# A change to a kernel

A Trainium2 kernel in raw Bass. Each change is traced through the code before it is run; then its result is given, and at the end why.

## The inputs

From the reference program:

~~~python
D_MODEL = 1024
BATCH = 1
SEQ = 256
DEPTH = 1
DEC_BATCH = 8
DEC_SEQ = 1
PAST_LEN = 256
PAGE_SIZE = 128
H_A = 4
DK_A = 128
DV_A = 128
W_A = H_A * DV_A
HGRN_CHUNK = 64
H_B = 4
DK_B = 64
DV_B = 2 * DK_B
QK_B = H_B * 2 * DK_B
W_B = H_B * DV_B
Q_BLOCK = 128
NEG_INF = -1e30
N_EXPERTS = 32
TOP_K = 4
D_FF = D_MODEL
SWIGLU_LIMIT = 7.0
SWIGLU_ALPHA = 1.702
MOE_BLOCK = 128
EPS = 1e-6
IN_SPLITS = (W_A, 2 * W_A, 3 * W_A, 4 * W_A, 4 * W_A + QK_B, 4 * W_A + 2 * QK_B,
             4 * W_A + 2 * QK_B + W_B, 4 * W_A + 2 * QK_B + W_B + D_MODEL)
D_IN = 4 * W_A + 2 * QK_B + W_B + 2 * D_MODEL
kernel_name = 'hgrn2_diffattn_moe_decoder_step'
~~~

The reference program's inputs, by name, type and shape:

~~~text
x_prompt: float32 [1, 256, 1024]
x_sample: float32 [8, 1, 1024]
cache_k: float32 [1, 20, 128, 4, 128]
cache_v: float32 [1, 20, 128, 4, 128]
state_hgrn: float32 [1, 8, 4, 128, 128]
page_table: int32 [8, 2]
c_prompt: float32 [1, 1024]
c_sample: float32 [8, 1024]
w_mod: float32 [1, 1024, 6144]
b_mod: float32 [1, 6144]
g_pre_mix: float32 [1, 1024]
g_post_mix: float32 [1, 1024]
g_pre_ffn: float32 [1, 1024]
g_post_ffn: float32 [1, 1024]
w_in: float32 [1, 1024, 5632]
hgrn_lb: float32 [2, 512]
g_hgrn: float32 [1, 4, 128]
lam_q1: float32 [1, 64]
lam_k1: float32 [1, 64]
lam_q2: float32 [1, 64]
lam_k2: float32 [1, 64]
g_subln: float32 [1, 128]
w_proj_a: float32 [1, 512, 1024]
w_proj_b: float32 [1, 512, 1024]
w_out: float32 [1, 1024, 1024]
w_router: float32 [1, 1024, 32]
b_router: float32 [1, 32]
w_gate_up: float32 [1, 32, 1024, 2048]
b_gate_up: float32 [1, 32, 2048]
w_down: float32 [1, 32, 1024, 1024]
b_down: float32 [1, 32, 1024]
~~~

## The kernel

This version passes the check below. Parts that the changes do not touch are left out, as marked.

~~~python
import math
from contextlib import ExitStack
import numpy as np
import concourse.bass as bass
from concourse import mybir
F32 = mybir.dt.float32
BF16 = mybir.dt.bfloat16
I32 = mybir.dt.int32
U32 = mybir.dt.uint32
ALU = mybir.AluOpType
ACT = mybir.ActivationFunctionType
AX = mybir.AxisListType.X
P = 128
D = 1024
KC = D // P
TP = 256
NS = 8
T = TP + NS
# ... lines 19 to 21 left out
W = H * DV
CHUNK = 64
NHC = TP // CHUNK
# ... lines 25 to 27 left out
E = 32
TOPK = 4
M = 32
MAXB = E + T * TOPK // M + 1
LIMIT = 7.0
ALPHA = 1.702
SIG_MAX = 1.0 / (1.0 + math.exp(-ALPHA * LIMIT))
EPS = 1e-6
LAM_INIT = 0.2
NEG = -1e30
SLOT = 2048
UNIT = 4096
# ... lines 40 to 45 stand in the diff
                ("sbias", PAST + 1), ("pair", 32), ("selt", NS), ("maps", 2), ("lamc", 2)]
CONST = {}
_at = 0
for _n, _w in CONST_WIDTHS:
    CONST[_n] = (_at, _w)
    _at += _w
NCONST = _at
def constants():
# ... lines 54 to 71 left out
    put("scan", np.tile((np.arange(T) % CHUNK != 0) & (np.arange(T) < TP), (P, 1)))
# ... lines 73 to 91 left out
for _i, _u in enumerate(IN_ORDER):
# ... lines 93 to 98 left out
UNIT_AT = {u: n for n, u in enumerate(UNITS)}
# ... lines 100 to 106 left out
AUX = {n: i for i, n in enumerate(AUX_ORDER)}
PROJ_ORDER = [n for u in IN_ORDER for n in IN_NAMES[u]]
PROJ = {n: i for i, n in enumerate(PROJ_ORDER)}
NPROJ = len(PROJ_ORDER)
def build(nc, a, o):
    ctx = ExitStack()
    with ctx:
        def sb(name, shape, dt=F32):
            return ctx.enter_context(nc.sbuf_tensor(name, shape, dt))
        sems = {}
        def S(name):
            if name not in sems:
                sems[name] = ctx.enter_context(nc.semaphore(name))
            return sems[name]
        big = sb("big", [P, (NSLOT - 1) * UNIT])
        late = big[:, 0:8 * SLOT]
        ring = big[:, 8 * SLOT:12 * SLOT]
        low = {}
        at = 12 * SLOT
        for n, w in (("x", NCH * D), ("gates", 2 * KC * T), ("agT", H * T), ("va", 2 * W), ("vb", 2 * W), ("vas", W),
                     ("vbs", W), ("lamv", 256), ("cT", KC * 32), ("vrows", P), ("VTs", 72), ("VT", P)):
            low[n] = big[:, at:at + w]
            at += w
        assert at <= 9 * UNIT, at
# ... lines 131 to 140 left out
        cst = sb("cst", [P, NCONST])
        wide = sb("wide", [P, NCH * D])
        hTG = sb("hTG", [P, KC * T + 2 * D])
        hT = hTG[:, 0:KC * T].rearrange("p (k t) -> p k t", k=KC)
        mod = sb("mod", [P, 3, 512])
        gpost = sb("gpost", [P, 512])
        gpre = sb("gpre", [64, 512])
        G = hTG[:, KC * T:KC * T + 2 * D].rearrange("p (s n) -> p s n", s=2)
        att_even = sb("att", [P, 2, 384])
        tok = sb("tok", [P, W])
        biases = sb("biases", [96, 2 * D], BF16)
        sel = sb("sel", [96, E], BF16)
        zeros = sb("zeros", [96, P], BF16)
        small = sb("small", [P, 672])
        A1 = sb("A1", [P, KC, 9])
# ... lines 156 to 162 stand in the diff
        q_rows = nc.dram_tensor("q_rows", (NS, W), F32, kind="Internal").ap()
        g_rows = nc.dram_tensor("g_rows", (4, 9, D), F32, kind="Internal").ap()
        PB = [ctx.enter_context(nc.psum_tensor(f"PB{i}", [P, 512], F32)) for i in range(8)]
        def C(name, rows=P):
            at, w = CONST[name]
            return cst[0:rows, at:at + w]
# ... lines 169 to 171 left out
        AQ, FG, LN, GC, KK, KD, ET, OA, OB = (
# ... lines 173 to 190 left out
        eps = sb("eps", [P, 1])
# ... lines 192 to 204 left out
        Gf = hTG[:, KC * T:KC * T + 2 * D]
# ... lines 206 to 211 left out
        bias_f = gates[0:E, 0:3 * D]
        bias_t = gates[0:E, 3 * D:4 * D]
        wr = sb("wr", [P, KC, E])
        wrA = C("scan")[:, 0:KC * E].rearrange("p (k e) -> p k e", k=KC)
        br = sb("br", [P, E])
# ... lines 217 to 230 left out
        for n, w in (("ssq", 3), ("rs", 3), ("lb", 12), ("omlb", 4), ("lam", 8), ("egl", 16), ("nm", 16),
                     ("l", 16), ("r", 16), ("snm", 1), ("sl", 1), ("sr", 1), ("top", 24), ("idx", 24),
                     ("idf", 24), ("ge", 12), ("gs", 3), ("gr", 3), ("g", 12), ("grel", 12),
                     ("nb", 32), ("incl", 32), ("cmp", 32), ("first", NCH), ("y2", 6), ("vaT", 32), ("vbT", 32),
# ... lines 235 to 238 left out
        def sv(n, lo=0, hi=None, rows=P, r0=0):
            s, w = sm[n]
            return small[r0:rows, s + lo:s + (w if hi is None else hi)]
        mo = {}
# ... lines 243 to 245 left out
        mo["glu"], mo["lin"], mo["sig"] = (modf[0:64, i * 512:(i + 1) * 512] for i in range(3))
        act_rows = modf[:, 2 * 512:2 * 512 + 256]
        mo["y"] = tok[:, :]
        mo["y_part"] = cst[:, CONST["scan"][0] - 64:CONST["scan"][0] + 448]
        mo["eq"] = attf[:, 0:NCH * TOPK * M]
        mo["Pm"] = attf[:, 384:384 + NCH * M]
        mo["PgT"] = attf[:, 480:480 + T]
        b_down = [modf[:, 0:512], gpost[:, :]]
        gate_T = wr[:, :, :].rearrange("p k e -> p (k e)")[:, 0:NCH * E]
        mo["xT"] = cst[:, dead:dead + 256]
        mo["actT"] = cst[:, dead + 256:dead + 512]
# ... lines 257 to 260 left out
        place = mo["Pm"].rearrange("p (c e) -> p c e", c=NCH)
        ytile = cst[:, dead:dead + D]
        mo["eqG"] = cst[:, dead + 1088:dead + 1472]
        mo["Pg"] = cst[:, dead + 512:dead + 608]
        x1_last = modf[:, 0:D]
        squares = cst[:, dead:dead + 512]
        ffn_scale = [(0, 768, attf), (768, D, C("sbias")[:, 0:256])]
        ffn_shift = [(0, 512, tok[:, :]), (512, D, gpost[:, :])]
        ffn_scale_s = [(0, D, modf[0:NS, 0:D])]
        ffn_shift_s = [(0, 512, modf[0:NS, 1024:1536]), (512, D, gpre[0:NS, :])]
        def x1_of(c):
            return x1_last if c == 1 else x[:, c, :]
# ... lines 273 to 278 stand in the diff
        def acc(c, half):
            return acc_of[c, half][:, :]
        def unit_slot(n):
            if n % NSLOT == NSLOT - 1:
                return hTG[:, 0:UNIT]
            return big[:, (n % NSLOT) * UNIT:(n % NSLOT + 1) * UNIT]
        def unit_landed(n):
            return S(f"w{n % NSLOT}_landed"), 16 * (n // NSLOT + 1)
# ... lines 287 to 305 left out
        def _(sp):
            wmod = a["w_mod"][0].rearrange("(k p) n -> p k n", p=P)
            win = a["w_in"][0].rearrange("(k p) n -> p k n", p=P)
            def load_unit(n):
                e, u = n // NU, n % NU
                if u < 4:
                    src = a["w_gate_up"][0, e, u * 2 * P:(u + 1) * 2 * P, :].rearrange("(p r) n -> p (r n)", r=2)
                else:
                    src = a["w_down"][0, e, (u - 4) * 4 * P:(u - 3) * 4 * P, :].rearrange("(p r) n -> p (r n)", r=4)
                sp.dma_start(unit_slot(n), src).then_inc(unit_landed(n)[0], 16)
            def load_pa():
                w = a["w_proj_a"][0].rearrange("(h p) n -> p h n", p=P)
                sp.wait_ge(S("self_ready"), 1)
                sp.wait_ge(S("pd_ready"), H)
                sp.dma_start(pa_tile[0], w[:, :, 0:512]).then_inc(S("pa0_landed"), 16)
                sp.wait_ge(S("ms_ready"), 1)
                sp.dma_start(pa_tile[1], w[:, :, 512:1024]).then_inc(S("pa1_landed"), 16)
            for dst, src in ((vrows[VC:VC + 8, :], a["c_prompt"].rearrange("a (k p) -> (a k) p", p=P)),
                             (vrows[VC + 8:VC + 72, :], a["c_sample"].rearrange("a (k p) -> (a k) p", p=P)),
                             (ident, a["consts"][:, 0:P])):
                sp.dma_start(dst, src).then_inc(S("small_loaded"), 16)
            sp.dma_start(x[:, 0:2, :], a["x_prompt"][0].rearrange("(c p) d -> p c d", p=P)).then_inc(S("x_loaded"), 16)
            for n, u in enumerate(UNITS):
                if n >= 4:
                    sem, value = after_unit(n - 4)
                    sp.wait_ge(S(sem), value)
# ... lines 332 to 334 left out
                if u[0] == "mod":
                    src = wmod[:, u[2], u[1] * 2048:(u[1] + 1) * 2048]
                elif u[0] == "in":
                    src = win[:, :, u[1] * 512 + u[2] * 256:u[1] * 512 + (u[2] + 1) * 256]
                    dst = dst.rearrange("p (k n) -> p k n", k=KC)
                elif u[0] == "pb":
                    w = a["w_proj_b"][0].rearrange("(h p) n -> p h n", p=P)
                    src = w[:, :, u[1] * 512:(u[1] + 1) * 512]
                    dst = dst.rearrange("p (h n) -> p h n", h=H)
                else:
                    src = a["w_out"][0, u[1] * 256:(u[1] + 1) * 256, :].rearrange("(k p) n -> p k n", p=P)
                    dst = dst.rearrange("p (k n) -> p k n", k=2)
                sp.dma_start(dst, src).then_inc(S(f"piece{n % 4}_landed"), 16)
                if u == ("wo", 1):
                    sp.wait_ge(S("s0_ready"), H)
                    load_unit(0)
                    sp.wait_ge(S("out_stored"), 32)
                    sp.wait_ge(S("oa_gated"), 1)
                    load_unit(8)
            sp.wait_ge(S("merge_full"), 2 * KC)
            sp.wait_ge(S("st_stored"), 16)
            for h in range(2):
                sp.wait_ge(S(f"s0_{h}_stored"), 32)
            for n in range(1, 4):
                load_unit(n)
            sp.wait_ge(S("merge_free"), 2 * KC)
            load_unit(7)
            sp.wait_ge(S("wo_half_used"), 1)
            load_unit(4)
            sp.wait_ge(S("yo_full"), 4)
            load_unit(5)
            sp.wait_ge(S("x_spilled"), 32)
            sp.wait_ge(S("x1_half"), 2 * NCH)
            sp.wait_ge(S("aux_full"), AUX["xa1"] + 1)
            load_unit(6)
            sp.wait_ge(S("aux_full"), AUX["rt1"] + 1)
            load_unit(9)
            sp.wait_ge(S("tab_ready"), 1)
            for n in range(NSLOT, NLOAD):
                e, u = (n - NSLOT) // NU, (n - NSLOT) % NU
# ... lines 375 to 381 stand in the diff
            sp.dma_start(g2r[:, 0, :], bass.AP(g_rows.tensor, 9 * D, [[0, P], [1, D]])).then_inc(S("g2_loaded"), 16)
            for j in range(4):
                cols = slice(j * 256, (j + 1) * 256)
# ... lines 385 to 391 stand in the diff
        @block.gpsimd
        def _(pool):
            pool.dma_start(pgt[0:1, :], a["page_table"].rearrange("(a b) n -> a (b n)", a=1)).then_inc(S("pg_loaded"), 16)
            pool.memset(mod[:, :, :], 0.0).then_inc(S("zeroed"), 1)
            pool.wait_ge(S("zeroed"), 1)
            for j in range(4):
                src = bass.AP(a["b_mod"].tensor, j * 512, [[0, 9], [2048, 3], [1, 512]])
                pool.dma_start(mod[32 * j:32 * j + 9, :, :], src).then_inc(S("bmod_loaded"), 16)
            pool.wait_ge(S("hT_ready"), KC)
            for i, n in enumerate(("lam_q1", "lam_k1", "lam_q2", "lam_k2")):
                pool.dma_start(lamv[:, i, :], bass.AP(a[n].tensor, 0, [[0, P], [1, 64]])).then_inc(S("lam_loaded"), 16)
            pool.dma_start(bias_f[:, 0:2 * D], a["b_gate_up"][0]).then_inc(S("bias_loaded"), 16)
            for j in range(4):
                g = a["g_post_mix"] if j < 2 else a["g_post_ffn"]
                src = bass.AP(g.tensor, (j % 2) * 512, [[0, 32], [1, 512]])
                pool.dma_start(gpost[32 * j:32 * j + 32, :], src).then_inc(S("gpost_loaded"), 16)
            for j in range(2):
                src = bass.AP(a["g_pre_ffn"].tensor, j * 512, [[0, 32], [1, 512]])
                pool.dma_start(gpre[32 * j:32 * j + 32, :], src).then_inc(S("gpost_loaded"), 16)
# ... lines 411 to 415 left out
            def pages(b, dst, cache, sem):
                for g in range(NPG):
                    page = pool.value_load(pgt[0:1, b * NPG + g:b * NPG + g + 1], min_val=0,
                                           max_val=a["cache_k"].shape[1] - 1)
                    src = a[cache][0, bass.ds(page, 1), :, :, :].rearrange("a p h n -> p (a h n)")
                    pool.dma_start(dst[:, b % 2, g, :], src).then_inc(S(f"{sem}{b % 2}_loaded"), 16)
# ... lines 422 to 426 left out
            for b in range(NS):
# ... lines 428 to 430 left out
                src = bass.AP(q_rows.tensor, b * W, [[0, P], [1, W]])
                pool.dma_start(q_all[:, b, :], src).then_inc(S(f"k{b % 2}_loaded"), 16)
# ... lines 433 to 452 left out
            for which, (g, first) in enumerate(((1, 0), (2, 2), (1, 2), (2, 0))):
# ... lines 454 to 459 left out
            pool.dma_start(G[:, 0, :], bass.AP(g_rows.tensor, 0, [[0, P], [1, D]])).then_inc(S("g1_loaded"), 16)
# ... lines 461 to 466 left out
            for which, parts in ((2, ffn_shift), (3, ffn_scale)):
                for lo, hi, dst in parts:
                    pool.dma_start(dst, bass.AP(g_rows.tensor, which * 9 * D + lo, [[0, P], [1, hi - lo]])
                                   ).then_inc(S("ffn_loaded"), 16)
            pool.wait_ge(S("x1_ready"), 1)
            pool.dma_start(x_spill[TP:T, :], x[0:NS, 2, :]).then_inc(S("x_spilled"), 16)
# ... lines 473 to 475 left out
            pool.dma_start(x_spill[P:TP, :], x1_last).then_inc(S("last_spilled"), 16)
# ... lines 477 to 479 left out
            for lo, hi, row in ffn_shift:
                pool.tensor_tensor(xn[:, 1, lo:hi], xn[:, 1, lo:hi], row, ALU.add).then_inc(S("h2_ready"), 1)
            pool.wait_ge(S("h2_ready"), NCH + 2)
            pool.wait_ge(S("aux_full"), AUX["xb1"] + 1)
            pool.wait_ge(S("last_spilled"), 16)
            for j in range(4):
# ... lines 486 to 494 stand in the diff
                if AUX[name] >= 3:
                    pe.wait_ge(S("aux_free"), AUX[name] - 2)
                return aux(name)
            def full(mm):
                mm.then_inc(S("aux_full"), 1)
            def unit(*key):
                n = UNIT_AT[key]
                pe.wait_ge(S(f"piece{n % 4}_landed"), 16 * (n // 4 + 1))
# ... lines 503 to 519 left out
            def mods_after(u, half):
                for _ in range(MODS_AFTER[2 * IN_ORDER.index(u) + half]):
# ... lines 522 to 533 left out
            def in_T(u, *between):
                for j, name in enumerate(IN_NAMES[u]):
# ... lines 536 to 548 left out
            def in_tok(u, *between):
                names = IN_NAMES[u]
                banks = [proj_bank(n) for n in names]
                for half in range(2):
                    w = unit("in", u, half)
# ... lines 554 to 565 left out
                    mm.then_inc(S("proj_full" if half else "tok_half"), 1)
# ... lines 567 to 611 left out
            def rows_from(name, src, cols, n):
                bank = begin(name)
                pe.wait_ge(S("proj_free"), PROJ["bq3" if src is QT else "bk3"] + 1)
# ... lines 615 to 745 left out
            def branch(name, src, first):
                for s in range(KC):
# ... lines 748 to 751 left out
                    else:
                        pe.wait_ge(S(f"pa{s // 4}_landed"), 16)
# ... lines 754 to 833 left out
            def down_biases():
                pe.wait_ge(S("bdown_loaded"), 16 * 8)
                pe.wait_ge(S("gate_T_ready"), 1)
                for c in range(2):
                    for half in range(2):
                        for j in range(4):
                            rows = slice(32 * j, 32 * j + 32)
                            pe.matmul(acc(c, half)[rows, :], gate_T[rows, c * E:(c + 1) * E], b_down[half][rows, :],
                                      start=False, stop=False, tile_position=(32 * j, 32 * j))
                for j in range(4):
                    rows = slice(32 * j, 32 * j + 32)
                    pe.matmul(ACC2[rows, 0:256], gate_T[rows, 2 * E:3 * E],
                              b_down[j // 2][rows, (j % 2) * 256:(j % 2 + 1) * 256],
                              start=False, stop=False, tile_position=(32 * j, 32 * j))
            def groups(row):
                return row.rearrange("p (t u h j c) -> p t j h u c", t=2, u=2, h=2, j=2)
            def gather():
                for c in range(NCH):
                    for j in range(4):
                        by_row = xn[:, c, :].rearrange("t (u g i r) -> t g u r i", u=4, g=4, r=2)[:, j]
                        mm = pe.matmul(MISC[32 * j:32 * j + 32, 0:256], mo["Pm"][:, c * M:(c + 1) * M],
                                       by_row, start=(c == 0), stop=(c == NCH - 1))
                mm.then_inc(S("gathered"), 1)
            def scatter_prompt(last, chunks=(0, 1)):
                for c in chunks:
                    for half in range(2):
                        rows = slice(64 * half + 32 * c, 64 * half + 32 * c + 32)
                        mm = pe.matmul(acc(c, half), mo["PgT"][rows, c * P:(c + 1) * P], mo["y"][rows, :],
                                       start=False, stop=last, tile_position=(64 * half + 32 * c, 0))
                return mm
            def scatter_samples(last):
                for j in range(4):
                    rows = slice(32 * j, 32 * j + 32)
                    mm = pe.matmul(ACC2[32 * j:32 * j + NS, 0:256], mo["PgT"][rows, TP:T],
                                   mo["y"][rows, (j % 2) * 256:(j % 2 + 1) * 256], start=False, stop=last,
                                   tile_position=(32 * j, 32 * j))
                mm.then_inc(S("scattered"), 1)
            def gates_T():
                for c in range(NCH):
                    n = rows_of[c]
                    for j in range(4):
                        mm = pe.matmul(GU[32 * j:32 * j + 32, c * P:c * P + n], mo["Pg"][0:n, c * M:(c + 1) * M],
                                       ident[0:n, 0:n], start=True, stop=True, tile_position=(0, 32 * j))
                mm.then_inc(S("gates_turned"), 1)
            def gate_up(e, b):
# ... lines 879 to 883 left out
                    for u in range(4):
                        pe.wait_ge(*unit_landed(e * NU + u))
                        w = unit_slot(e * NU + u)
                        for r in range(2):
                            for j in range(4):
                                mm = pe.matmul(GU[32 * j:32 * j + 32, :], mo["xT"][:, (2 * u + r) * M:(2 * u + r + 1) * M],
                                               groups(w[:, r * 2 * D:(r + 1) * 2 * D])[:, j // 2, j % 2],
                                               start=False, stop=(u == 3 and r == 1))
                        mm.then_inc(S("w_used"), 1)
            def rest(e, b):
                    pe.wait_ge(S("P_ready"), b + 2)
                    pe.wait_ge(S("y_ready"), b + 1)
                    gather()
                    scatter_prompt(False)
                    scatter_samples(False)
                    pe.wait_ge(S("pg_ready"), b + 1)
                    pe.wait_ge(S("gu_free"), b + 1)
                    pe.wait_ge(S("sig_ready"), b + 1)
# ... lines 902 to 910 stand in the diff
                                               w[:, r * D + half * 512:r * D + (half + 1) * 512],
                                               start=(u == 0 and r < 2), stop=(u == 1 and r >= 2))
                        mm.then_inc(S("w_used"), 1)
            pe.wait_ge(S("P_ready"), 1)
            pe.wait_ge(S("h2_ready"), NCH + 2)
            gather()
            pe.wait_ge(S("aux_free"), AUX["rt1"] + 1)
            zero(ACC2, 256)
# ... lines 919 to 922 left out
            for e in range(E):
                if e == 2:
                    down_biases()
                if e == 0:
                    with pe.Fori(0, blocks_of_first) as b:
                        gate_up(e, b)
                        pe.wait_ge(S("tab_ready"), 1)
                        pe.reg_load(blocks_of_first, tab[0:1, 1:2])
                        rest(e, b)
                    continue
                first = pe.value_load(tab[0:1, e:e + 1], min_val=0, max_val=MAXB)
                last = pe.value_load(tab[0:1, e + 1:e + 2], min_val=1, max_val=MAXB)
                with pe.Fori(first, last) as b:
# ... lines 936 to 946 stand in the diff
            mm.then_inc(S("samples_summed"), 1)
        @block.scalar
        def _(act):
            chain = {}
            def do(ins, sem="act_link"):
                chain[sem] = chain.get(sem, 0) + 1
                ins.then_inc(S(sem), 1)
                act.wait_ge(S(sem), chain[sem])
            for dst, src in ((vrows[VG1:VG1 + 8, :], a["g_pre_mix"].rearrange("a (k p) -> (a k) p", p=P)),
# ... lines 956 to 959 left out
                act.dma_start(dst, src).then_inc(S("small_loaded"), 16)
# ... lines 961 to 965 left out
            for c in range(NCH):
                n = rows_of[c]
                do(act.activation(hTf[0:n, 0:D], x[0:n, c, :], ACT.Square,
                                  accum_out=sv("ssq", c, c + 1, n)))
            do(act.activation(sv("rs"), sv("ssq"), ACT.Sqrt, scale=1.0 / D, bias=eps[:, :]), "rms_ready")
            act.wait_ge(S("vt_ready"), 2)
            do(act.activation(sv("lb", 4, 12), sv("lb", 4, 12), ACT.Exp), "lbe_ready")
            for k in range(KC):
# ... lines 974 to 976 left out
                act.nop().then_inc(S("aux_free"), 1)
# ... lines 978 to 983 left out
            def prompt_exp(h, m):
                i = 2 * h + m
                act.wait_ge(S("s_ready"), i + 1)
                for q, (lo, hi) in enumerate(((0, P), (P, 3 * P))):
                    c = 2 * i + q
                    s = att[h % 2][:, m, lo:hi]
                    do(act.activation(s, s, ACT.Exp, bias=sv("nm", c, c + 1), accum_out=sv("l", c, c + 1)), "p_ready")
# ... lines 991 to 1005 left out
            act.dma_start(o[3][0, 0].rearrange("(c p) h n -> p c (h n)", p=P), vb[:, :, :]).then_inc(S("out_stored"), 16)
# ... lines 1007 to 1015 left out
            act.dma_start(o[6][0, :, 0].rearrange("b h n -> b (h n)"), vbs[:, :]).then_inc(S("out_stored"), 16)
# ... lines 1017 to 1057 left out
            for i in range(3):
# ... lines 1059 to 1061 left out
                act.nop().then_inc(S("aux_free"), 1)
            do(act.activation(RAf, RAf, ACT.Exp, scale=-0.5), "hrms_ready")
            def y_square(c, i):
                n = rows_of[c]
                if c == 2:
                    act.wait_ge(S("aux_full"), AUX[f"ys{i}"] + 1)
                    src = aux(f"ys{i}")
                else:
                    act.wait_ge(S("yo_full"), 2 * c + i + 1)
                    src = PB[2 * c + i]
                do(act.activation(squares[0:n, :], src[0:n, :], ACT.Square,
                                  accum_out=sv("y2", 2 * c + i, 2 * c + i + 1, n)), "squares_ready")
            def x1T_copy(c, i, name):
# ... lines 1075 to 1077 left out
                act.nop().then_inc(S("aux_free"), 1)
            act.wait_ge(S("rows_stored"), 144)
            for step, c in enumerate(CHUNKS):
# ... lines 1081 to 1088 left out
                do(act.activation(sv("rs", c, c + 1, n), sv("rs", c, c + 1, n), ACT.Sqrt, scale=1.0 / D,
                                  bias=eps[0:n, :]), "roots_ready")
                for i in range(2):
                    act.wait_ge(S("x1_half"), 2 * step + i + 1)
                    cols = slice(i * 512, (i + 1) * 512)
                    do(act.activation(squares[0:n, :], x1_of(c)[0:n, cols], ACT.Square,
                                      accum_out=sv("s2", 2 * c + i, 2 * c + i + 1, n)), "squares_ready")
# ... lines 1096 to 1100 left out
                do(act.activation(sv("rs2", c, c + 1, n), sv("rs2", c, c + 1, n), ACT.Sqrt, scale=1.0 / D,
                                  bias=eps[0:n, :]), "roots_ready")
            for step, c in enumerate(CHUNKS):
                n = rows_of[c]
                act.wait_ge(S("top_ready"), step + 1)
                do(act.activation(sv("ge", 4 * c, 4 * c + 4, n), sv("top", 8 * c, 8 * c + 4, n), ACT.Exp,
                                  bias=sv("gr", c, c + 1, n), accum_out=sv("gs", c, c + 1, n)), "ge_ready")
            act.wait_ge(S("last_spilled"), 16)
            act.wait_ge(S("tab_ready"), 1)
            nblocks = act.value_load(tab[0:1, E:E + 1], min_val=1, max_val=MAXB)
            with act.Fori(0, nblocks) as b:
                act.wait_ge(S("w_used"), b * NU + 4)
                act.activation(mo["sig"], GU[0:64, :], ACT.Sigmoid, scale=ALPHA).then_inc(S("sig_ready"), 1)
                act.wait_ge(S("gates_turned"), b + 2)
                act.activation(mo["PgT"], GU[:, 0:T], ACT.Copy).then_inc(S("pgT_ready"), 1)
                act.wait_ge(S("w_used"), b * NU + NU)
                act.wait_ge(S("y_ready"), b + 1)
# ... lines 1118 to 1139 stand in the diff
            act.wait_ge(S("out_stored"), 16 * 4)
            act.wait_ge(S("samples_stored"), 16 * 4)
            act.wait_ge(S("tok_stored"), 16 * 3)
            act.wait_ge(S("st_stored"), 16)
            for h in range(2):
                act.wait_ge(S(f"s0_{h}_stored"), 32)
        @block.vector
        def _(dve):
            chain = {}
            def do(ins, sem="dve_link"):
                chain[sem] = chain.get(sem, 0) + 1
                ins.then_inc(S(sem), 1)
                dve.wait_ge(S(sem), chain[sem])
# ... lines 1153 to 1155 left out
            def ts(out, in_, s1, s2, op0, op1=None, sem="dve_link"):
                do(dve.tensor_scalar(out, in_, s1, s2, op0, op1) if op1 is not None
                   else dve.tensor_scalar(out, in_, s1, None, op0), sem)
            def tt(out, x0, x1, op, sem="dve_link"):
                do(dve.tensor_tensor(out, x0, x1, op), sem)
            def stt(out, x0, s, x1, op0, op1, sem="dve_link"):
                do(dve.scalar_tensor_tensor(out, x0, s, x1, op0, op1), sem)
            def copy(out, in_, sem="dve_link"):
# ... lines 1164 to 1169 left out
            dve.nop().then_inc(S("aux_free"), 1)
            dve.nop().then_inc(S("vt_ready"), 1)
# ... lines 1172 to 1175 left out
            dve.nop().then_inc(S("vt_ready"), 1)
# ... lines 1177 to 1180 left out
            do(dve.reciprocal(sv("rs"), sv("rs")))
            for c in range(NCH):
                n = rows_of[c]
                ts(xn[0:n, c, :], x[0:n, c, :], sv("rs", c, c + 1, n), None, ALU.mult)
            dve.nop().then_inc(S("xn_ready"), 1)
            def mod_rows(g):
# ... lines 1187 to 1199 left out
                dve.nop().then_inc(S("mod_free"), 1)
            def scale_cols(A, b4, kind, gains):
                src = b4.rearrange("p (q j r) -> p j q r", q=4, j=4)[:, 2 * kind:2 * kind + 2, :, 0:9]
# ... lines 1203 to 1205 left out
            def shift_cols(SH, b4, kind):
                src = b4.rearrange("p (q j r) -> p j q r", q=4, j=4)[:, 2 * kind:2 * kind + 2, :, 0:9]
                for j in range(2):
                    copy(SH[:, 4 * j:4 * j + 4, :], src[:, j])
            def free():
                dve.nop().then_inc(S("aux_free"), 1)
# ... lines 1212 to 1219 left out
            for k in range(KC):
                ts(hT[:, k, 0:TP], hT[:, k, 0:TP], A1[:, k, 0:1], SH1[:, k, 0:1], ALU.mult, ALU.add, sem="hT_ready")
# ... lines 1222 to 1230 left out
            dve.nop().then_inc(S("lam_dots"), 1)
            dve.wait_ge(S("bias_loaded"), 16)
            ts(bias_f[:, D:2 * D], bias_f[:, D:2 * D], 1.0, None, ALU.add)
            for i in range(2):
                cols = slice(i * D, (i + 1) * D)
# ... lines 1236 to 1240 left out
            def rows_out(name, dst, ready=None):
                copy(dst, bank(name)[0:dst.shape[0], 0:dst.shape[1]])
                free()
                if ready:
                    dve.nop().then_inc(S(ready), 1)
            def query(b):
# ... lines 1247 to 1251 left out
                dve.nop().then_inc(S("k_used"), 1)
            def biased(h, m):
# ... lines 1254 to 1261 left out
                dve.nop().then_inc(S("s_ready"), 1)
            def difference(h):
# ... lines 1264 to 1267 left out
                for q, (lo, hi) in enumerate(((0, P), (P, 3 * P))):
                    r0, r1 = sv("r", 4 * h + q, 4 * h + q + 1), sv("r", 4 * h + 2 + q, 4 * h + 3 + q)
                    ts(s[:, 0, lo:hi], s[:, 0, lo:hi], r0, None, ALU.mult)
                    stt(pr(h)[:, lo:hi], s[:, 1, lo:hi], r1, s[:, 0, lo:hi], ALU.mult, ALU.add)
                dve.nop().then_inc(S("pd_ready"), 1)
# ... lines 1273 to 1312 left out
            dve.nop().then_inc(S("f_ready"), 1)
# ... lines 1314 to 1319 left out
            dve.nop().then_inc(S("gc_ready"), 1)
            probs(1)
            for h in range(H):
                last = GC[:, h, CHUNK - 1:TP:CHUNK].unsqueeze(2).to_broadcast([P, NHC, CHUNK])
                tt(LN[:, h, 0:TP].rearrange("p (c t) -> p c t", c=NHC), last,
                   GC[:, h, 0:TP].rearrange("p (c t) -> p c t", c=NHC), ALU.subtract)
            dve.nop().then_inc(S("gd_ready"), 1)
# ... lines 1327 to 1330 left out
            dve.nop().then_inc(S("hg_qk"), 1)
# ... lines 1332 to 1337 left out
            dve.nop().then_inc(S("self_ready"), 1)
# ... lines 1339 to 1342 left out
            dve.nop().then_inc(S("ss_ready"), 1)
            dve.wait_ge(S("egl_ready"), 1)
            tt(LN[:, :, 0:TP], LN[:, :, 0:TP], KK[:, :, 0:TP], ALU.mult)
            dve.nop().then_inc(S("hg_k2"), 1)
# ... lines 1347 to 1356 left out
            dve.nop().then_inc(S("pair_ready"), 1)
# ... lines 1358 to 1383 left out
            def sample_state(h):
# ... lines 1385 to 1392 left out
                dve.nop().then_inc(S("s0_ready"), 1)
            def head_sum(branch, msf):
                for i in range(3):
                    cols = slice(i * 352, (i + 1) * 352)
                    ts(msf[:, cols], bank(f"n{branch}{i}")[:, 0:352], 1.0 / DV, None, ALU.mult)
                    free()
                dve.nop().then_inc(S("ms_ready"), 1)
            def head_norm(branch, OT, ms, msf):
# ... lines 1401 to 1406 left out
                dve.nop().then_inc(S("oF_ready"), 1)
# ... lines 1408 to 1417 left out
            dve.nop().then_inc(S("state_ready"), 1)
# ... lines 1419 to 1433 left out
            dve.nop().then_inc(S("ob_ready"), 1)
# ... lines 1435 to 1450 left out
            dve.nop().then_inc(S("oa_ready"), 1)
# ... lines 1452 to 1461 left out
            dve.nop().then_inc(S("oa_gated"), 1)
# ... lines 1463 to 1474 left out
            def y_gain(c, i):
# ... lines 1476 to 1478 left out
                cols = slice(i * 512, (i + 1) * 512)
                src = bank(f"ys{i}") if c == 2 else PB[2 * c + i]
# ... lines 1481 to 1488 left out
            def residual(c):
# ... lines 1490 to 1492 left out
                for i in range(2):
                    cols = slice(i * 512, (i + 1) * 512)
                    stt(x1_of(c)[0:n, cols], xn[0:n, c, cols], sv("rs", c, c + 1, n), x[0:n, c, cols], ALU.mult, ALU.add,
                        "x1_half")
                dve.nop().then_inc(S("x1_ready"), 1)
# ... lines 1498 to 1506 left out
            def h2_rows(c):
# ... lines 1508 to 1513 left out
                dve.nop().then_inc(S("h2_ready"), 1)
# ... lines 1515 to 1530 left out
            def top_less(c):
                n = rows_of[c]
                ts(sv("gr", c, c + 1, n), sv("top", 8 * c, 8 * c + 1, n), -1.0, None, ALU.mult, sem="top_ready")
# ... lines 1534 to 1547 left out
            tt(hT[:, :, TP:T], bank("xs")[:, 0:KC * NS].rearrange("p (k b) -> p k b", k=KC), A2[:, :, 1:9], ALU.mult)
            dve.nop().then_inc(S("xsT_ready"), 1)
# ... lines 1550 to 1564 left out
            for lo, hi, row in ffn_scale:
                stt(xn[:, 1, lo:hi], x1_last[:, lo:hi], sv("rs2", 1, 2), row, ALU.mult, ALU.mult)
            dve.nop().then_inc(S("h2_ready"), 1)
# ... lines 1568 to 1570 left out
            eq3 = mo["eq"].rearrange("p (g m) -> p g m", m=M)
            g3 = sv("grel").unsqueeze(2).to_broadcast([P, NCH * TOPK, M])
            ge3 = sv("ge").unsqueeze(2).to_broadcast([P, NCH * TOPK, M])
            eq_sum = mo["eq"].rearrange("p (c k m) -> p c m k", c=NCH, k=TOPK)
            P3 = mo["Pm"].rearrange("p (c m) -> p c m", c=NCH)
            eqG3 = mo["eqG"].rearrange("p (g m) -> p g m", m=M)
            eqG_sum = mo["eqG"].rearrange("p (c k m) -> p c m k", c=NCH, k=TOPK)
            Pg3 = mo["Pg"].rearrange("p (c m) -> p c m", c=NCH)
            pos = bank("pos")[:, 0:NCH * E].rearrange("p (c e) -> p c e", c=NCH)
            stt(sv("first"), pos[:, :, 0], 1.0, mask[:, :, 0], ALU.add, ALU.mult)
            do(dve.scalar_tensor_tensor(P3, C("iota_slot").unsqueeze(1).to_broadcast([P, NCH, M]), 1.0,
                                        sv("first").unsqueeze(2).to_broadcast([P, NCH, M]), ALU.add, ALU.is_equal), "P_ready")
            over = mo["eq"][:, 0:9 * E].rearrange("p (e s) -> p e s", e=E)
            dve.wait_ge(S("totals_full"), 1)
            tt(over, GU[:, 0:E].unsqueeze(2).to_broadcast([P, E, 9]),
               C("steps").unsqueeze(1).to_broadcast([P, E, 9]), ALU.is_gt, "totals_read")
            do(dve.memset(mo["PgT"], 0.0), "pgT_ready")
            dve.wait_ge(S("gathered"), 1)
            dve.transpose(mo["xT"], MISC[:, 0:256]).then_inc(S("xT_ready"), 1)
            do(dve.tensor_reduce(sv("nb"), over, AX, ALU.add))
# ... lines 1591 to 1596 stand in the diff
            top_less(1)
            do(dve.memset(mo["y"], 0.0), "y_ready")
            dve.nop().then_inc(S("gates_turned"), 1)
            tt(sv("cmp"), sv("incl"), sv("nb"), ALU.subtract)
            stt(place, sv("cmp").unsqueeze(1).to_broadcast([P, NCH, E]), float(M), pos, ALU.mult, ALU.add)
            free()
# ... lines 1603 to 1607 left out
            for step, c in enumerate(CHUNKS):
                n = rows_of[c]
                dve.wait_ge(S("ge_ready"), step + 1)
                do(dve.reciprocal(sv("gs", c, c + 1, n), sv("gs", c, c + 1, n)))
                ts(sv("ge", 4 * c, 4 * c + 4, n), sv("ge", 4 * c, 4 * c + 4, n), sv("gs", c, c + 1, n), None, ALU.mult)
                pick = picked[:, c, :, :]
                tt(pick[0:n], onehot[0:n, c, :, :], sv("ge", 4 * c, 4 * c + 4, n).unsqueeze(2).to_broadcast([n, TOPK, E]), ALU.mult)
                do(dve.tensor_reduce(lg[0:n, c, :], pick[0:n].rearrange("p k e -> p e k"), AX, ALU.add))
            do(dve.transpose(gate_T, lg.rearrange("p c e -> p (c e)")))
            for j in range(1, 4):
                copy(gate_T[32 * j:32 * j + 32, 2 * E:3 * E], gate_T[0:32, 2 * E:3 * E])
# ... lines 1619 to 1625 stand in the diff
                dve.wait_ge(S("grel_moved"), b + 1)
                dve.tensor_tensor(eq3, iota, g3, ALU.is_equal).then_inc(S("eq_ready"), 1)
                dve.wait_ge(S("eq_ready"), b + 1)
                dve.wait_ge(S("gathered"), b + 1)
                dve.tensor_reduce(P3, eq_sum, AX, ALU.add).then_inc(S("P_ready"), 1)
                dve.wait_ge(S("gates_turned"), b + 1)
                dve.tensor_reduce(Pg3, eqG_sum, AX, ALU.add).then_inc(S("pg_ready"), 1)
                dve.wait_ge(S("w_used"), b * NU + 4)
                dve.tensor_scalar(mo["lin"], GU[64:128, :], 1.0 + LIMIT, 1.0 - LIMIT, ALU.min, ALU.max
                                  ).then_inc(S("lin_ready"), 1)
                dve.wait_ge(S("lin_ready"), b + 1)
                dve.wait_ge(S("sig_ready"), b + 1)
                dve.scalar_tensor_tensor(mo["lin"], GU[0:64, :], LIMIT, mo["lin"], ALU.min, ALU.mult
                                         ).then_inc(S("gu_free"), 1)
                dve.wait_ge(S("gu_free"), b + 1)
                for h in range(2):
                    cols = slice(h * 256, (h + 1) * 256)
                    mm = dve.scalar_tensor_tensor(act_rows[64 * h:64 * h + 64, :], mo["sig"][:, cols], SIG_MAX,
                                                  mo["lin"][:, cols], ALU.min, ALU.mult)
                mm.then_inc(S("act_ready"), 1)
                dve.wait_ge(S("act_ready"), b + 1)
                dve.transpose(mo["actT"].rearrange("p (k m) -> p k m", m=M),
# ... lines 1648 to 1679 stand in the diff
        "w_router", "b_router", "w_gate_up", "b_gate_up", "w_down", "b_down"]
_OUTS = [(1, TP, D), (NS, 1, D), (1, 1, TP, H, DV), (1, 1, TP, H, DV), (1, 1, H, P, DV),
         (1, NS, 1, H, DV), (1, NS, 1, H, DV), (1, NS, H, P, DV)]
def kernel(**inputs):
    import concourse.bacc as bacc
    from concourse.bass_utils import run_bass_kernel_spmd
# ... lines 1686 to 1692 left out
    outs = [nc.dram_tensor(f"out_{i}", s, F32, kind="ExternalOutput").ap() for i, s in enumerate(_OUTS)]
# ... lines 1694 to 1696 left out
~~~

## The check

Each version is built for the chip and then run in the instruction-level simulator with its race detector on. The run must end, and the outputs must be finite and agree with the reference within bounds. A version can fail by a data race, a semaphore race, a deadlock, NaN or inf, wrong values, a read of memory that it has not written, or a refusal by the build. The simulator fills memory that was never written with NaN and refuses most reads of bytes that still belong to an earlier tile.

## Change 1, to the kernel above

~~~diff
--- before.py
+++ after.py
@@ -40,6 +40,7 @@
 NSLOT = 10
 NU = 6
 NLOAD = E * NU
+LAST_ROWS = [(0, 2), (2, 3), (3, 4)]
 D_IN = 5632
 CONST_WIDTHS = [("ident", 128), ("ones", 128), ("tri", 128), ("iota_slot", M), ("iota_e", E), ("onehot_e", E),
                 ("steps", 9), ("slot", 1), ("causal", 128), ("bias", H * 384), ("scan", T),
@@ -156,7 +157,7 @@
         SH1 = sb("SH1", [P, KC, 9])
         A2 = sb("A2", [P, KC, 9])
         SH2 = sb("SH2", [P, KC, 9])
-        tab = sb("tab", [1, E + 1], I32)
+        tab = sb("tab", [1, E + 2], I32)
         used_tab = sb("used_tab", [1, E], I32)
         pgt = sb("pgt", [1, NS * NPG], I32)
         x_spill = nc.dram_tensor("x_spill", (T, D), F32, kind="Internal").ap()
@@ -273,6 +274,7 @@
         x1r = big[:, 3 * UNIT:3 * UNIT + NCH * D].rearrange("p (c d) -> p c d", c=NCH)
         g2r = big[:, 4 * UNIT:4 * UNIT + 2 * D].rearrange("p (s d) -> p s d", s=2)
         outr = big[:, 5 * UNIT:5 * UNIT + NCH * D].rearrange("p (c d) -> p c d", c=NCH)
+        out_sq = big[:, 2 * UNIT:2 * UNIT + 512]
         acc_of = {(0, 0): PB[0], (0, 1): PB[1], (1, 0): PB[2], (1, 1): PB[3]}
         GU = PB[4]
         DN, MISC, ACC2 = (PB[5 + ((AUX["pos"] + 1) + i) % 3] for i in range(3))
@@ -375,7 +377,13 @@
                 if n == NSLOT or u == 0:
                     before = sp.value_load(used_tab[0:1, e:e + 1], min_val=0, max_val=NU * MAXB)
                 sp.wait_ge(S("w_used"), before + (u + 1))
-                load_unit(n)
+                if n < NLOAD - 1:
+                    load_unit(n)
+                else:
+                    src = a["w_down"][0, E - 1, 4 * P:8 * P, :].rearrange("(p r) n -> p (r n)", r=4)
+                    for i, (r0, r1) in enumerate(LAST_ROWS):
+                        cols = slice(r0 * D, r1 * D)
+                        sp.dma_start(unit_slot(n)[:, cols], src[:, cols]).then_inc(S(f"last{i}_landed"), 16)
             before = sp.value_load(used_tab[0:1, E - 2:E - 1], min_val=0, max_val=NU * MAXB)
             sp.wait_ge(S("w_used"), before + NU)
             sp.dma_start(x1r[:, 0:2, :], x_spill[0:TP, :].rearrange("(c p) d -> p c d", p=P)).then_inc(S("x1_back"), 16)
@@ -385,7 +393,7 @@
                 sp.dma_start(x1r[32 * j:32 * j + NS, 2, 0:256], x_spill[TP:T, cols]).then_inc(S("x1_back"), 16)
                 sp.dma_start(g2r[32 * j:32 * j + NS, 1, 0:256], g_rows[1, 1:9, cols]).then_inc(S("g2_loaded"), 16)
             for j in range(2):
-                sp.wait_ge(S("final_ready"), 2)
+                sp.wait_ge(S("samples_ready"), 1)
                 sp.dma_start(o[1][:, 0, j * 256:(j + 1) * 256], outr[32 * j:32 * j + NS, 2, 0:256]
                              ).then_inc(S("samples_stored"), 16)
             sp.wait_ge(S("samples_stored"), 64)
@@ -486,9 +494,6 @@
                 for half in range(2):
                     pool.dma_start(b_down[half][32 * j:32 * j + 32, :], a["b_down"][0, :, half * 512:(half + 1) * 512]
                                    ).then_inc(S("bdown_loaded"), 16)
-            pool.wait_ge(S("x1_back"), 80)
-            pool.wait_ge(S("scaled"), 1)
-            pool.tensor_tensor(outr[:, 0, :], outr[:, 0, :], x1r[:, 0, :], ALU.add).then_inc(S("first_ready"), 1)
         @block.tensor
         def _(pe):
             def begin(name):
@@ -902,9 +907,15 @@
                     gates_T()
                     pe.wait_ge(S("actT_ready"), b + 1)
                     for u in range(2):
-                        pe.wait_ge(*unit_landed(e * NU + 4 + u))
+                        in_pieces = e * NU + 4 + u == NLOAD - 1
+                        if not in_pieces:
+                            pe.wait_ge(*unit_landed(e * NU + 4 + u))
                         w = unit_slot(e * NU + 4 + u)
                         for r in range(4):
+                            if in_pieces:
+                                for i, (r0, _r1) in enumerate(LAST_ROWS):
+                                    if r == r0:
+                                        pe.wait_ge(S(f"last{i}_landed"), 16)
                             for half in range(2):
                                 j = 2 * half + r % 2
                                 mm = pe.matmul(DN[32 * j:32 * j + 32, :], mo["actT"][:, (4 * u + r) * M:(4 * u + r + 1) * M],
@@ -936,11 +947,21 @@
                     gate_up(e, b)
                     rest(e, b)
             nblocks = pe.value_load(tab[0:1, E:E + 1], min_val=1, max_val=MAXB)
-            pe.wait_ge(S("y_ready"), nblocks + 1)
             pe.wait_ge(S("pgT_ready"), nblocks + 1)
+            pe.wait_ge(S("y_copied"), nblocks)
             pe.matmul(GU[0:32, 0:P], C("onehot_e"), ident, start=True, stop=True)
-            scatter_samples(True)
-            scatter_prompt(True).then_inc(S("scattered"), 1)
+            for j in range(4):
+                rows = slice(64 * (j // 2), 64 * (j // 2) + 64)
+                mm = pe.matmul(ACC2[32 * j:32 * j + NS, 0:256], mo["PgT"][rows, TP:T],
+                               mo["y_part"][rows, (j % 2) * 256:(j % 2 + 1) * 256], start=False, stop=True,
+                               tile_position=(64 * (j // 2), 32 * j))
+            mm.then_inc(S("scattered"), 1)
+            for c in range(2):
+                for half in range(2):
+                    rows = slice(64 * half, 64 * half + 64)
+                    mm = pe.matmul(acc(c, half), mo["PgT"][rows, c * P:(c + 1) * P], mo["y_part"][rows, :],
+                                   start=False, stop=True, tile_position=(64 * half, 0))
+                mm.then_inc(S("scattered"), 1)
             pe.wait_ge(S("m2_ready"), 1)
             for j in range(4):
                 mm = pe.matmul(GU[32 * j:32 * j + 32, 0:1], C("onehot_e"), sv("y2", 4, 5), start=True, stop=True)
@@ -1118,22 +1139,26 @@
                 act.activation(mo["y_part"], DN[:, :], ACT.Copy).then_inc(S("y_copied"), 1)
             do(act.activation(sv("sl"), eps[:, :], ACT.Sqrt))
             act.wait_ge(S("scattered"), nblocks + 1)
-            do(act.activation(outr[:, 2, 0:256], ACC2[:, 0:256], ACT.Square, accum_out=sv("y2", 4, 5)), "m2_ready")
-            act.wait_ge(S("scattered"), nblocks + 2)
+            do(act.activation(out_sq[:, 0:256], ACC2[:, 0:256], ACT.Square, accum_out=sv("y2", 4, 5)), "m2_ready")
             for c in range(2):
+                act.wait_ge(S("scattered"), nblocks + 2 + c)
                 for half in range(2):
-                    do(act.activation(outr[:, c, half * 512:(half + 1) * 512], acc(c, half), ACT.Square,
+                    if half:
+                        act.wait_ge(S("gain_read"), 2 * c + 2)
+                    do(act.activation(out_sq, acc(c, half), ACT.Square,
                                       accum_out=sv("y2", 2 * c + half, 2 * c + half + 1)), "m2_ready")
+            def root(c):
                 act.wait_ge(S("m2_summed"), c + 1)
                 do(act.activation(sv("rs", c, c + 1), sv("ssq", c, c + 1), ACT.Sqrt, scale=1.0 / D,
                                   bias=eps[:, :]), "mrms_ready")
+            root(0)
             act.wait_ge(S("samples_summed"), 1)
             do(act.activation(sv("rs", 2, 3), GU[:, 0:1], ACT.Sqrt, scale=1.0 / D, bias=eps[:, :]), "mrms_ready")
-            act.wait_ge(S("first_ready"), 1)
-            act.dma_start(o[0][0, 0:P, :], outr[:, 0, :]).then_inc(S("out_stored"), 16)
-            act.wait_ge(S("final_ready"), 1)
-            act.dma_start(o[0][0, P:TP, :], outr[:, 1, :]).then_inc(S("out_stored"), 16)
-            act.wait_ge(S("final_ready"), 2)
+            root(1)
+            for c in range(2):
+                act.wait_ge(S("final_ready"), c + 1)
+                act.dma_start(o[0][0, c * P:(c + 1) * P, :], outr[:, c, :]).then_inc(S("out_stored"), 16)
+            act.wait_ge(S("samples_ready"), 1)
             for j in range(2, 4):
                 act.dma_start(o[1][:, 0, j * 256:(j + 1) * 256], outr[32 * j:32 * j + NS, 2, 0:256]
                               ).then_inc(S("samples_stored"), 16)
@@ -1591,6 +1616,7 @@
             do(dve.tensor_tensor_scan(sv("incl"), C("ones")[:, 0:E], sv("nb"), 0.0, ALU.mult, ALU.add))
             do(dve.memset(tab[0:1, :], 0))
             copy(tab[0:1, 1:E + 1], sv("incl", rows=1))
+            ts(tab[0:1, E + 1:E + 2], sv("incl", E - 1, E, rows=1), -1.0, None, ALU.add)
             ts(used_tab[0:1, :], sv("incl", rows=1), -1.0, float(NU), ALU.add, ALU.mult)
             dve.nop().then_inc(S("tab_ready"), 1)
             top_less(0)
@@ -1619,7 +1645,8 @@
             dve.nop().then_inc(S("gate_T_ready"), 1)
             dve.wait_ge(S("last_spilled"), 16)
             nblocks = dve.value_load(tab[0:1, E:E + 1], min_val=1, max_val=MAXB)
-            with dve.Fori(0, nblocks) as b:
+            before_last = dve.value_load(tab[0:1, E + 1:E + 2], min_val=1, max_val=MAXB)
+            def expert_block(b):
                 dve.tensor_tensor(eqG3, eq3, ge3, ALU.mult).then_inc(S("eqG_ready"), 1)
                 dve.tensor_scalar(sv("grel"), sv("grel"), float(-M), None, ALU.add).then_inc(S("grel_moved"), 1)
                 dve.wait_ge(S("eqG_ready"), b + 1)
@@ -1648,32 +1675,41 @@
                               act_rows.rearrange("p (u i r) -> p u r i", u=2, r=4)).then_inc(S("actT_ready"), 1)
                 dve.wait_ge(S("gathered"), b + 2)
                 dve.transpose(mo["xT"], MISC[:, 0:256]).then_inc(S("xT_ready"), 1)
+            with dve.Fori(0, before_last) as b:
+                expert_block(b)
                 dve.wait_ge(S("y_copied"), b + 1)
                 for j in range(4):
                     rows, other = slice(32 * j, 32 * j + 32), slice(32 * (j ^ 1), 32 * (j ^ 1) + 32)
                     mm = dve.tensor_tensor(mo["y"][rows, :], DN[rows, :], mo["y_part"][other, :], ALU.add)
                 mm.then_inc(S("y_ready"), 1)
+            expert_block(before_last)
             dve.wait_ge(S("x1_back"), 80)
             dve.wait_ge(S("g2_loaded"), 80)
-            for c in range(2):
+            def gained(c, half):
+                cols = slice(half * 512, (half + 1) * 512)
+                tt(outr[:, c, cols], acc(c, half), g2r[:, 0, cols], ALU.mult, "gain_read")
+            def summed(c):
                 dve.wait_ge(S("m2_ready"), 2 * c + 3)
                 tt(sv("ssq", c, c + 1), sv("y2", 2 * c, 2 * c + 1), sv("y2", 2 * c + 1, 2 * c + 2), ALU.add,
                    "m2_summed")
-                dve.wait_ge(S("mrms_ready"), c + 1)
+            def finished(c):
                 do(dve.reciprocal(sv("rs", c, c + 1), sv("rs", c, c + 1)))
-                for half in range(2):
-                    cols = slice(half * 512, (half + 1) * 512)
-                    stt(outr[:, c, cols], acc(c, half), sv("rs", c, c + 1), g2r[:, 0, cols], ALU.mult, ALU.mult)
-                if c == 0:
-                    dve.nop().then_inc(S("scaled"), 1)
-                else:
-                    tt(outr[:, c, :], outr[:, c, :], x1r[:, c, :], ALU.add)
-                    dve.nop().then_inc(S("final_ready"), 1)
+                stt(outr[:, c, :], outr[:, c, :], sv("rs", c, c + 1), x1r[:, c, :], ALU.mult, ALU.add, "final_ready")
+            dve.wait_ge(S("m2_ready"), 1)
+            tt(outr[:, 2, 0:256], ACC2[:, 0:256], g2r[:, 1, 0:256], ALU.mult, "gain_read")
+            for c in range(2):
+                dve.wait_ge(S("scattered"), nblocks + 2 + c)
+                gained(c, 1)
+                dve.wait_ge(S("m2_ready"), 2 * c + 2)
+                gained(c, 0)
+                summed(c)
+            dve.wait_ge(S("mrms_ready"), 1)
+            finished(0)
+            dve.wait_ge(S("mrms_ready"), 2)
+            do(dve.reciprocal(sv("rs", 2, 3), sv("rs", 2, 3)))
             dve.wait_ge(S("mrms_ready"), 3)
-            do(dve.reciprocal(sv("rs", 2, 3), sv("rs", 2, 3)))
-            stt(outr[:, 2, 0:256], ACC2[:, 0:256], sv("rs", 2, 3), g2r[:, 1, 0:256], ALU.mult, ALU.mult)
-            tt(outr[:, 2, 0:256], outr[:, 2, 0:256], x1r[:, 2, 0:256], ALU.add)
-            dve.nop().then_inc(S("final_ready"), 1)
+            finished(1)
+            stt(outr[:, 2, 0:256], outr[:, 2, 0:256], sv("rs", 2, 3), x1r[:, 2, 0:256], ALU.mult, ALU.add, "samples_ready")
 _INS = ["x_prompt", "x_sample", "cache_k", "cache_v", "state_hgrn", "page_table", "c_prompt", "c_sample",
         "w_mod", "b_mod", "g_pre_mix", "g_post_mix", "g_pre_ffn", "g_post_ffn", "w_in", "hgrn_lb", "g_hgrn",
         "lam_q1", "lam_k1", "lam_q2", "lam_k2", "g_subln", "w_proj_a", "w_proj_b", "w_out",
~~~

### Trace

1. The hunks in order:
   - `LAST_ROWS` is a new constant with three row ranges.
   - `tab` grows from [1,33] to [1,34].
   - `out_sq` is a new view of `big`, the first 512 columns of slot 2.
   - SP: unit 191 is loaded as three DMAs on `last0..2_landed`. Sample stores wait on `samples_ready` instead of `final_ready`.
   - Pool: the add into `outr[:, 0, :]` goes, along with its waits and `first_ready`.
   - PE `rest`: per-piece waits for unit 191.
   - PE tail: contracts 64 rows of `y_part` instead of 32 rows of `y`. It waits on `y_copied`, and `scattered` gets three increments.
   - ACT tail: squares go to `out_sq`, with new `gain_read` waits, `root(c)` and changed waits before the stores.
   - DVE: writes `tab[E+1]`, peels the last block out of the loop, and has a new tail with `gain_read`, `final_ready` and `samples_ready`.

2. Unit 191. Here 191 = 31*6+5, so e=31, u=5, slot 1. `load_unit` would read rows `(5-4)*4*P:(5-3)*4*P`, which is `4 * P:8 * P`, the same source. The pieces cover columns 0:2048, 2048:3072 and 3072:4096. Does PE wait before each piece? At r=0 it waits `last0` (r 0 and 1), at r=2 `last1`, at r=3 `last2`. Each DMA has its own semaphore that reaches 16, so no partial counts mix. Repeated trips of expert 31 re-wait on a value that stays met. WAR: slot 1 last held unit 181 = 30*6+1, and SP waits `before + (u + 1)` with (191-10)//6=30, u=1. Nobody waits on `unit_landed(191)` any more: PE skips it under `in_pieces`. Closed.

3. `tab[E + 1]`. The memset fills all 34 words, `copy` fills 1..32, then `ts(tab[0:1, E + 1:E + 2], sv("incl", E - 1, E, rows=1), -1.0, ...)` writes incl[31]-1 = nblocks-1. The fp32-to-int32 form matches the neighbouring `used_tab` write. All go through `do`, before the `tab_ready` nop. `before_last` is loaded later on DVE itself, with `min_val=1`. The printed loops use one block index throughout, so the last block has index nblocks-1 and `expert_block(before_last)` is given that index.

4. Peeled block counts, taking nblocks=40 and before_last=39.
   - Trips 0..38 each increment `y_ready`. With the initial memset this ends at 40.
   - PE and ACT wait `b + 1` for b=39, which is 40. Met.
   - Inside the peeled call, `w_used` waits 39*6+4, `gathered` waits 40 then 41. PE issues one gather before the loops and one per block, 41 in all. Met.
   - Passing from trip 38 to the peeled block meets the same instruction neighbours as a back edge: the `y` adds, then the `eqG` product. The product reads neither `y` nor `DN`. The earlier `Pg3` reduction read `eqG`; PE waits on `pg_ready` before `gates_T`, that feeds `w_used`, and DVE's `y_copied` wait follows from it, so it has finished.

   No deadlock here.

5. Removed `pe.wait_ge(S("y_ready"), nblocks + 1)`. What else could it have guarded? PE now reads `y_part` and `PgT`. ACT writes `y_part` with `.then_inc(S("y_copied"), 1)`, 40 increments, and PE waits `nblocks`. `pgT_ready` is 1 from the memset plus 40, and PE waits 41. ACT's last overwrite of `y_part` waits `y_ready` 40, so DVE's trip-38 reads are over. `GU` is rewritten by the `onehot_e` matmul: its readers are the `PgT` copy (covered by `pgT_ready`) and the activation reads (covered by `gu_free` and `sig_ready` in `rest`). Closed.

6. Value of the new scatter. `DN` rows 32j hold half j//2, parity j%2 of r. The old `y` at block j was DN[j] + y_part[j^1], the full sum. `PgT` comes from `gates_T`, which puts the same transposed gates at all four 32j blocks. Contracting rows 64*half..+64 gives PgT^T(p0 + p1): the same sum. For the samples, j=0,1 use half 0 with columns 0 and 256; j=2,3 use half 1. That equals the old result apart from rounding order.

7. Legality and PE collisions. The stationary `PgT[rows, TP:T]` is 64x8 and the moving operand 64x256, both starting at partition 0 or 64. Output starts 32j, and the tile is (64*(j//2), 32*j). The Trainium skill's tensor engine page says the row position follows the operand start and the column position the output start, and these match. In `ACC2`, row tiles 0 and 64 share a bank but write different quadrants; the PSUM page measures collisions per bank × quadrant. For `acc(c, half)` the four outputs lie in PB[0..3], so one bank sees only one row tile in the tail. The last block's 32-row scatter into those banks is separated by `gates_T`, the down matmuls and the waits on ACT's copies. Closed.

8. `out_sq` and `outr` aliasing. Slot 2's last unit is 182 (e=30,u=2); slots 3, 4 and 5 hold 183, 184 and 185. All are expert 30. ACT's first `out_sq` write follows `scattered` nblocks+1, after every PE read, and PE waited for those loads. DVE's first `outr` write follows `m2_ready` 1. ACT's successive `out_sq` writes are each waited by `do`.

9. Bank sharing in the tail. `m2_ready`: 1 samples, 2 (0,0), 3 (0,1), 4 (1,0), 5 (1,1). `gain_read`: 1 samples, 2 (0,1), 3 (0,0), 4 (1,1), 5 (1,0).
   - ACC2: DVE reads it after `m2_ready` 1, so ACT is done.
   - PB[0]: ACT reads after `scattered` nblocks+2; DVE reads after `m2_ready` 2.
   - PB[1]: DVE reads first; ACT waits `gain_read` 2.
   - PB[2]: ACT, then DVE after 4. PB[3]: DVE, then ACT after `gain_read` 4.
   - PE meanwhile writes PB[2], PB[3] before their increment, then `GU`, which ACT reads only after `samples_summed`.

   Each bank has one engine at a time.

10. Deadlock in the tail? ACT does c=0 half 1 after `gain_read` 2, which DVE supplies after `scattered` alone. DVE `summed(0)` needs 3, already supplied. DVE `gained(1, 1)` gives 4, ACT c=1 half 1 follows, `summed(1)` needs 5. ACT `root(0)` needs `m2_summed` 1; `mrms_ready` runs root 0, samples, root 1, matching DVE's waits 1, 2, 3. PE's sample sum needs only `m2_ready` 1. No cycle.

11. Results and stores. (acc*g2)*rs + x1 equals the old acc*rs*g2 + x1. `finished` reads `x1r` after `x1_back` 80 (16 + 4*16). The Pool add is replaced by this `stt`, so nothing waits on `first_ready` or `scaled`. `final_ready` reaches 2 and ACT waits 1, 2; `samples_ready` reaches 1 and both SP and ACT wait on it. Rows of `x1r[:, 2]` and `g2r[:, 1]` outside the sample rows still hold weights of the same tensor: written and not stored. `tensor_tensor` and the squares take one PSUM input each. Two semaphores go and five appear; the full count is in left-out lines.

12. Weighing: no fault was found. The riskiest new access is DVE and ACT reading the `acc` banks alternately; it closes with `act.wait_ge(S("gain_read"), 2 * c + 2)` and `dve.wait_ge(S("m2_ready"), 2 * c + 2)`. Residual doubt lies in the builder's treatment of the 64x32 tile and runtime wait values. The forecast is a pass.

Verdict before the run: it passes the check (chance of passing: 84 in 100).

### Result

The version passed the check.

## Why change 1 passed

A near version failed with a data race:

~~~text
PsumBankConflict: PSUM bank conflict (core 0): DVE READ(PB7) and the earlier Activation READ(PB7) both use PSUM bank 7, partitions 0-31, and nothing orders them: the earlier instruction is Activation instruction #272 and engine DVE is only synchronized with Activation instructions through #270.
Prior Instruction I-7590 : ACT Activation wait:S[scattered]>=R[Activation_tmp_7587] out=[dt.float32@big_set+8192:[[36864, 128], [1, 256]], dt.float32@small_set+314:[[672, 128], [1, 1]]] in=[dt.float32@PB7_set:[[512, 128], [1, 256]], 0, 1, 0] func=ActivationFunctionType.Square  update:S[m2_ready]++1
[cut]
~~~

From that version to this one (the hunks that bear on the fault; 4 others are left out):

~~~diff
--- before.py
+++ after.py
@@ -1144,4 +1144,6 @@
                 act.wait_ge(S("scattered"), nblocks + 2 + c)
                 for half in range(2):
+                    if half:
+                        act.wait_ge(S("gain_read"), 2 * c + 2)
                     do(act.activation(out_sq, acc(c, half), ACT.Square,
                                       accum_out=sv("y2", 2 * c + half, 2 * c + half + 1)), "m2_ready")
@@ -1667,23 +1671,22 @@
                                                   mo["lin"][:, cols], ALU.min, ALU.mult)
                 mm.then_inc(S("act_ready"), 1)
-                dve.wait_ge(S("act_ready"), b)
+                dve.wait_ge(S("act_ready"), b + 1)
                 dve.transpose(mo["actT"].rearrange("p (k m) -> p k m", m=M),
                               act_rows.rearrange("p (u i r) -> p u r i", u=2, r=4)).then_inc(S("actT_ready"), 1)
-                dve.wait_ge(S("gathered"), b + 1)
+                dve.wait_ge(S("gathered"), b + 2)
                 dve.transpose(mo["xT"], MISC[:, 0:256]).then_inc(S("xT_ready"), 1)
-            with dve.Fori(1, nblocks) as b:
+            with dve.Fori(0, before_last) as b:
                 expert_block(b)
-                dve.wait_ge(S("y_copied"), b)
+                dve.wait_ge(S("y_copied"), b + 1)
                 for j in range(4):
                     rows, other = slice(32 * j, 32 * j + 32), slice(32 * (j ^ 1), 32 * (j ^ 1) + 32)
                     mm = dve.tensor_tensor(mo["y"][rows, :], DN[rows, :], mo["y_part"][other, :], ALU.add)
                 mm.then_inc(S("y_ready"), 1)
-            expert_block(nblocks)
+            expert_block(before_last)
             dve.wait_ge(S("x1_back"), 80)
             dve.wait_ge(S("g2_loaded"), 80)
-            def gained(c):
-                for half in range(2):
-                    cols = slice(half * 512, (half + 1) * 512)
-                    tt(outr[:, c, cols], acc(c, half), g2r[:, 0, cols], ALU.mult)
+            def gained(c, half):
+                cols = slice(half * 512, (half + 1) * 512)
+                tt(outr[:, c, cols], acc(c, half), g2r[:, 0, cols], ALU.mult, "gain_read")
             def summed(c):
                 dve.wait_ge(S("m2_ready"), 2 * c + 3)
@@ -1693,12 +1696,12 @@
                 do(dve.reciprocal(sv("rs", c, c + 1), sv("rs", c, c + 1)))
                 stt(outr[:, c, :], outr[:, c, :], sv("rs", c, c + 1), x1r[:, c, :], ALU.mult, ALU.add, "final_ready")
-            dve.wait_ge(S("scattered"), nblocks + 1)
-            tt(outr[:, 2, 0:256], ACC2[:, 0:256], g2r[:, 1, 0:256], ALU.mult)
-            dve.wait_ge(S("scattered"), nblocks + 2)
-            gained(0)
-            summed(0)
-            dve.wait_ge(S("scattered"), nblocks + 3)
-            gained(1)
-            summed(1)
+            dve.wait_ge(S("m2_ready"), 1)
+            tt(outr[:, 2, 0:256], ACC2[:, 0:256], g2r[:, 1, 0:256], ALU.mult, "gain_read")
+            for c in range(2):
+                dve.wait_ge(S("scattered"), nblocks + 2 + c)
+                gained(c, 1)
+                dve.wait_ge(S("m2_ready"), 2 * c + 2)
+                gained(c, 0)
+                summed(c)
             dve.wait_ge(S("mrms_ready"), 1)
             finished(0)
~~~

The easiest break is the tail, where ACT squares and DVE multiplies the same PSUM banks. For `ACC2`, DVE's `dve.wait_ge(S("m2_ready"), 1)` lets its read start only after ACT's square of that bank. For `acc(c, half)` the two engines take opposite halves: DVE reads half 1 first, and ACT reaches it only after `act.wait_ge(S("gain_read"), 2 * c + 2)`. DVE takes half 0 after `dve.wait_ge(S("m2_ready"), 2 * c + 2)`.

The near version had DVE wait `scattered` at `nblocks + 1`, the same value that released ACT. Both were ordered after PE but not against each other. Its message names such a pair: the ACT `Square` I-7590 reading PB7 with 256 columns, incrementing `m2_ready`, and a DVE read of PB7, which is likely the `ACC2` multiply. By the code, its `gained(0)` and ACT's squares likewise shared only `scattered` waits; no run shows those pairs.

The rule comes from the message and from the PSUM page of the Trainium skill: two engines may not be in one bank and quadrant at once, even when both only read.

The trace in hindsight. The forecast was right. Step 9 decided it, with step 10 showing that the added waits form no cycle. One clause of step 10 is false as worded: DVE does not supply `gain_read` 2 after `scattered` alone, since it first waits `x1_back`, `g2_loaded` and `m2_ready` 1. ACT gives `m2_ready` 1 before its wait for `gain_read` 2, so there is still no cycle. The recounts agree: `m2_ready` 1 to 5, `gain_read` 2 and 4 for half 1, `x1_back` 16 + 4*16 = 80, `y_ready` 1 + 39 = 40. Step 7 closed `ACC2` by the measured quadrant rule, while the same page also quotes that "different row tiles are not able to access the same PSUM bank at the same time"; on a chip this is not run. The result settles the doubt about the builder's treatment of the 64x32 tile and the semaphore count left open in step 11. Step 3's block numbering rested on printed loops only.

To carry over. When a change lets ACT and DVE both read one PSUM bank and quadrant, check that one waits, directly or through another engine, until the other's read is done; two waits for the same value of a PE semaphore order neither against the other.
